# A change to a kernel

A Trainium2 kernel in Tile for eight cores. Each change is traced through the code before it is run; then its result is given, and at the end why.

## The inputs

From the reference program:

~~~python
D_MODEL = 1024
BATCH = 1
SEQ = 1024
DEPTH = 1
HEAD_DIM = 64
CONV_CH = 256
CONV_WIDTH = 31
N_Q_HEADS = 12
N_KV_HEADS = 4
Q_PER_KV = N_Q_HEADS // N_KV_HEADS
NSA_WIDTH = N_Q_HEADS * HEAD_DIM
MIX_WIDTH = CONV_CH + NSA_WIDTH
KV_WIDTH = N_KV_HEADS * HEAD_DIM
CMP_LEN = 32
CMP_STRIDE = 16
CMP_HIDDEN = 256
SEL_BLOCK = 64
SEL_TOPK = 8
WINDOW = 512
Q_BLOCK = 64
N_BRANCH = 3
FORCED_BONUS = 1000.0
D_FF = -(-8 * D_MODEL // (3 * 256)) * 256
IN_COLS = 2 * CONV_CH + NSA_WIDTH + 6 * KV_WIDTH + N_BRANCH * N_Q_HEADS
EPS = 1e-6
kernel_name = "hymba_conformer_nsa_alibi_trunk"
_drawn_inputs = setup_float32
def setup_float32(seed: int = 0) -> dict:
    key = jax.random.key(0)
    ks = jax.random.split(key, 20)
    f32 = jnp.float32
    def nrm(k, shape, scale):
        return jax.random.normal(k, shape, f32) * scale
    return {
        "x": nrm(ks[0], (BATCH, SEQ, D_MODEL), 1.0),
        "attn_norm": 1.0 + nrm(ks[1], (DEPTH, D_MODEL), 0.05),
        "w_in": nrm(ks[2], (DEPTH, D_MODEL, IN_COLS), D_MODEL ** -0.5),
        "conv_w": nrm(ks[3], (DEPTH, CONV_WIDTH, CONV_CH), CONV_WIDTH ** -0.5),
        "conv_b": nrm(ks[4], (DEPTH, CONV_CH), 0.01),
        "conv_ln_g": 1.0 + nrm(ks[5], (DEPTH, CONV_CH), 0.05),
        "conv_ln_b": nrm(ks[6], (DEPTH, CONV_CH), 0.01),
        "cmp_k_pe": nrm(ks[7], (DEPTH, CMP_LEN, HEAD_DIM), 0.1),
        "cmp_k_w1": nrm(ks[8], (DEPTH, CMP_LEN, HEAD_DIM, CMP_HIDDEN), (CMP_LEN * HEAD_DIM) ** -0.5),
        "cmp_k_w2": nrm(ks[9], (DEPTH, CMP_HIDDEN, HEAD_DIM), CMP_HIDDEN ** -0.5),
        "cmp_v_pe": nrm(ks[10], (DEPTH, CMP_LEN, HEAD_DIM), 0.1),
        "cmp_v_w1": nrm(ks[11], (DEPTH, CMP_LEN, HEAD_DIM, CMP_HIDDEN), (CMP_LEN * HEAD_DIM) ** -0.5),
        "cmp_v_w2": nrm(ks[12], (DEPTH, CMP_HIDDEN, HEAD_DIM), CMP_HIDDEN ** -0.5),
        "w_out": nrm(ks[13], (DEPTH, MIX_WIDTH, D_MODEL), MIX_WIDTH ** -0.5),
        "ffn_norm": 1.0 + nrm(ks[14], (DEPTH, D_MODEL), 0.05),
        "w_gate_up": nrm(ks[15], (DEPTH, D_MODEL, 2 * D_FF), D_MODEL ** -0.5),
        "w_down": nrm(ks[16], (DEPTH, D_FF, D_MODEL), D_FF ** -0.5),
        "final_norm": 1.0 + nrm(ks[17], (D_MODEL,), 0.05),
    }
def setup_float32(seed=0):
    import zlib
    import numpy as np
    out = dict(_drawn_inputs(seed))
    spreads = {}
    factors = {'conv_b': 8.0,
     'conv_ln_g': 2.922,
     'conv_ln_b': 21.595,
     'cmp_k_pe': 38.743,
     'cmp_v_pe': 2.899}
    for name, (base, spread) in spreads.items():
        noise = np.random.default_rng([zlib.crc32(name.encode()), seed]).standard_normal(out[name].shape)
        drawn = base * np.exp(spread * noise) if base else spread * noise
        out[name] = jnp.asarray(drawn.astype(out[name].dtype))
    for name, factor in factors.items():
        out[name] = (out[name] * factor).astype(out[name].dtype)
    return out
def setup_inputs():
    return {k: jnp.asarray(v).astype(jnp.bfloat16) for k, v in setup_float32(0).items()}
~~~

## The kernel

This version passes the check below.

~~~python
import math
import numpy as np
import ml_dtypes
from concourse import mybir
import concourse.bass as bass
from concourse.libnrt import PhysicalAddress, get_dma_mask_from_physical, logical_to_physical_core_id
A = mybir.AluOpType
AF = mybir.ActivationFunctionType
AX = mybir.AxisListType
BF = mybir.dt.bfloat16
F32 = mybir.dt.float32
P = 128
D = 1024
DFF = 2816
NEG = -1e30
G8 = [list(range(8))]
NHC = 22
NCH = 11
def input_shard_spec():
    return {}
def _slopes():
    def p2(m):
        s = 2.0 ** (-8.0 / m)
        return [s ** (i + 1) for i in range(m)]
    return np.asarray(p2(8) + p2(16)[0::2][:4], dtype=np.float32)
def _bf(a):
    return np.ascontiguousarray(np.asarray(a, dtype=np.float32).astype(ml_dtypes.bfloat16))
def _tables():
    sl = _slopes().reshape(4, 3)
    hi = sl.astype(ml_dtypes.bfloat16).astype(np.float32)
    lo = sl - hi
    tq = np.zeros((4, 16, 4, 3, 128), np.float32)
    for r, v in enumerate((hi, lo, hi, lo)):
        tq[:, r] = v[:, None, :, None]
    tq[:, 4] = 1.0
    tk = np.zeros((2, 64, 8, 2, 128), np.float32)
    j = np.arange(128)
    for h in range(2):
        for a in range(8):
            kt = a - 1 + h
            if kt >= 0:
                for b in range(2):
                    tk[h, 2 * kt + b, a, :, b * 64:(b + 1) * 64] = 1.0
            else:
                tk[h, 20, a] = NEG
            tk[h, 16, a] = 128.0 * kt
            tk[h, 17, a] = 128.0 * kt
            tk[h, 18, a] = j
            tk[h, 19, a] = j
    tk = tk[:, :22]
    tkc = np.zeros((64, 64), np.float32)
    tkc[16] = 16.0 * np.arange(64)
    tkc[17] = tkc[16]
    tkc[20, 63] = NEG
    q = np.arange(128)[:, None]
    k = np.arange(128)[None, :]
    caus = np.where(k <= q, 0.0, NEG)
    edge = np.where(k > q, 0.0, NEG)
    t128 = np.zeros((128, 128 + 256 + 256), np.float32)
    t128[:, :128] = np.eye(128)
    t128[:, 128:256] = caus
    t128[:, 256:384] = edge
    t128[:, 384:512] = caus.T
    t128[:, 512:] = edge.T
    th = np.zeros((2, 128, 4 * 64 + 2 * 16), np.float32)
    n = np.arange(64)[None, :]
    jb = np.arange(16)[None, :]
    for h in range(2):
        for i in range(4):
            t = 128 * (h + 2 * i) + np.arange(128)[:, None]
            th[h, :, i * 64:(i + 1) * 64] = np.where((16 * n + 31 <= t) & (n < 63), 0.0, NEG)
            if i >= 2:
                cur = t // 64
                f = np.where((jb == 0) | (jb == cur) | (jb == cur - 1), 1000.0, 0.0)
                f = np.where(jb <= cur, f, NEG)
                th[h, :, 256 + (i - 2) * 16:256 + (i - 1) * 16] = f
    hm = np.ones((8, 32, 1), np.float32)
    hm[0] = 0.0
    return dict(tq=_bf(tq.reshape(4, 16, 1536)), tk=_bf(tk.reshape(2, 22, 2048)), tkc=_bf(tkc),
                t128=_bf(t128), th=_bf(th), hm=hm)
def kernel(tc, ins, outs):
    nc = tc.nc
    out = outs[0]
    T = {k: nc.inline_tensor(v, name="tbl_" + k) for k, v in _tables().items()}
    V, S, PE, SY, GP = nc.vector, nc.scalar, nc.tensor, nc.sync, nc.gpsimd
    a_pid = S.partition_id()
    a_half = a_pid % 2
    v_pid = V.partition_id()
    v_half = v_pid % 2
    x2d = ins["x"][0]
    win = ins["w_in"][0]
    from contextlib import ExitStack
    es = ExitStack()
    with es:
        cst = es.enter_context(tc.sbuf_pool(name="cst", bufs=1))
        ps = es.enter_context(tc.psum_pool(name="ps", bufs=1))
        def s1(shape, dt=F32):
            return ps.tile(shape, dt, name="s1", tag="s1", bufs=2, padded_shape=None)
        def s2(shape, dt=F32):
            return ps.tile(shape, dt, name="s2", tag="s2", bufs=2)
        def cv(shape, dt=F32):
            return ps.tile(shape, dt, name="cv", tag="cv", bufs=1)
        def trp(shape, dt=BF):
            return ps.tile(shape, dt, name="trp", tag="trp", bufs=2)
        def unit(tag, n, name, dt=BF):
            return cst.tile([P, n], dt, name=name, tag=tag)
        def G(i, name):
            return unit(f"G{i}", 4096, name)[:]
        wout = cst.tile([P, 8, 1024], BF, name="wout", tag="wout")
        kaug = cst.tile([P, 8, 2, 128], BF, name="kaug")
        vaug = [cst.tile([P, 8, 65], BF, name=f"vaug{b}") for b in range(2)]
        qa = [cst.tile([P, 4, 3, 128], BF, name=f"qa{b}") for b in range(2)]
        kcaug = cst.tile([P, 64], BF, name="kcaug")
        vc = cst.tile([64, 64], BF, name="vc")
        gates = cst.tile([P, 4, 9], F32, name="gates")
        t128 = cst.tile([P, 640], BF, name="t128")
        th = cst.tile([P, 288], BF, name="th")
        ident = t128[:, 0:128]
        mQ = t128[:, 128:384].rearrange("p (m k) -> p m k", m=2)
        mT = t128[:, 384:640].rearrange("p (m k) -> p m k", m=2)
        xo = cst.tile([P, D], BF, name="xo")
        cola = cst.tile([8, 128], BF, name="cola")
        colsrc = cst.tile([106, 128], BF, name="colsrc")
        gan = cst.tile([P, 8], F32, name="gan")
        cols = cst.tile([P, 106], F32, name="cols")
        mixT = cst.tile([P, 8, 128], BF, name="mixT")
        gfin = cst.tile([P, D], BF, name="gfin")
        hT = cst.tile([P, 8, 160], BF, name="hT")
        hm = cst.tile([32, 1], F32, name="hm")
        cb = cst.tile([1, 256], BF, name="cb")
        onesr = cst.tile([1, 128], BF, name="onesr")
        w2 = cst.tile([P, 2, 2, 64], BF, name="w2")
        rC = cst.tile([P, 2, 8, 64], BF, name="rC")
        sC = unit("rO", 1536, "sC")[:, 0:1024].rearrange("p (s k u) -> p s k u", s=8, k=2)
        def v3(ap, a):
            return ap.rearrange("p (a f) -> p a f", a=a)
        wB = v3(G(0, "wB"), 8)
        def cut(lo, hi, c0, c1):
            return win[lo * 128:hi * 128, c0:c1].rearrange("(k p) f -> p k f", p=P)
        S.dma_start(out=xo[:], in_=x2d[bass.ds(a_pid * 128, 128), :])
        S.dma_start(out=t128[:, 0:128], in_=T["t128"][:, 0:128])
        S.dma_start(out=cola[:], in_=ins["attn_norm"][0].rearrange("(a b) -> a b", b=128))
        for kk in range(2):
            SY.dma_start(out=wB[:, kk * 4:kk * 4 + 4, 0:256], in_=cut(kk * 4, kk * 4 + 4, 1792, 2048))
            SY.dma_start(out=wB[:, kk * 4:kk * 4 + 4, 256:512], in_=cut(kk * 4, kk * 4 + 4, 2304, 2560))
        sy_pid = SY.partition_id()
        sy_half = sy_pid % 2
        sy_g = (sy_pid >> 1).with_bounds(min_val=0, max_val=3)
        wV = v3(G(1, "wV"), 8)
        wA = v3(G(2, "wA"), 8)
        w1 = [G(3 + i, f"w1{i}").rearrange("p (j f) -> p j f", j=16) for i in range(2)]
        wC = v3(G(7, "wC"), 8)
        diag = [G(8 + i, f"diag{i}")[:, 0:31 * 128].rearrange("p (k f) -> p k f", k=31) for i in range(2)]
        wQ = v3(unit("D0", 6144, "wQ")[:], 8)
        sQ = unit("D1", 6144, "sQ")[0:64, 0:3072].rearrange("p (s r u) -> p s r u", s=8, r=3)
        rQ = unit("D2", 6144, "rQ")[0:64, 0:3072].rearrange("p (s r u) -> p s r u", s=8, r=3)
        xhh = G(10, "xhh")
        xw = [xhh[:, 1040:2064].rearrange("p (k f) -> p k f", k=2), xhh[:, 0:1040].rearrange("p (k f) -> p k f", k=2)]
        sV = xhh[:, 2064:3160].rearrange("p (s f) -> p s f", s=8)
        dsc = unit("D3", 2048, "accpcs", F32)
        rV = dsc[:, 768:1536].bitcast(BF)[:, 0:1233].rearrange("p (s f) -> p s f", s=9)
        xh, hh = xhh[0:32, 0:1024], xhh[0:32, 1024:2048]
        wg = cst.tile([P, 8, 36], BF, name="wg")
        p1 = tc.sbuf_pool(name="p1", bufs=1)
        p1p = p1.__enter__()
        ss = cst.tile([P, 2], F32, name="ss")
        zt = cst.tile([P, 128], BF, name="zt")
        V.memset(zt[:], 0.0)
        eps = cst.tile([P, 1], F32, name="eps")
        V.memset(eps[:], 1e-6)
        ones = cst.tile([P, 128], BF, name="ones")
        V.memset(ones[:], 1.0)
        scr = cst.tile([P, 2], F32, name="scr")
        S.activation(scr[:, 0:1], eps[:], AF.Sqrt)
        def warm(n, tl=None, after=None):
            if n:
                wp = tl([P, 4, 128]) if tl else ps.tile([P, 4, 128], F32, name="wp", tag="po", bufs=1)
                for _ in range(n):
                    w_ = PE.matmul(wp[:], zt[:], zt[:].unsqueeze(1).to_broadcast([P, 4, 128]), start=True, stop=True)
                    if after is not None:
                        dep(w_, after, "keep the array clocked while the exchange is under way")
        warm(13)
        GP.memset(ss[:, 1:2], 1.0)
        V.memset(kaug[64:128], 0.0)
        V.memset(kaug[96:98], 1.0)
        GP.memset(qa[0][64:128], 0.0)
        GP.memset(qa[1][64:128], 0.0)
        SY.dma_start(out=xh, in_=x2d[bass.ds((sy_pid * 128 + 992) % 1024, 32), :])
        SY.dma_start(out=hm[:], in_=T["hm"][bass.ds(sy_pid, 1)].rearrange("a p o -> (a p) o"))
        for kk in range(4):
            SY.dma_start(out=wQ[:, kk * 2:kk * 2 + 2], in_=cut(kk * 2, kk * 2 + 2, 512, 1280))
        SY.dma_start(out=kaug[64:86].rearrange("p a b c -> p (a b c)"),
                     in_=T["tk"][bass.ds(sy_half, 1)].rearrange("a p f -> (a p) f"))
        for b in (1, 0):
            SY.dma_start(out=qa[b][80:96].rearrange("p a b c -> p (a b c)"),
                         in_=T["tq"][bass.ds(sy_g, 1)].rearrange("a p f -> (a p) f"))
        gatedA = []
        for kk in range(4):
            gatedA.append(SY.dma_start(out=wA[:, kk * 2:kk * 2 + 2], in_=cut(kk * 2, kk * 2 + 2, 1280, 1792)))
        SY.dma_start(out=t128[:, 128:], in_=T["t128"][:, 128:])
        GP.dma_start(out=colsrc[44:106], in_=ins["conv_w"][0].rearrange("k (c f) -> (k c) f", f=128))
        GP.dma_start(out=colsrc[0:8], in_=ins["ffn_norm"][0].rearrange("(a b) -> a b", b=128))
        GP.dma_start(out=colsrc[8:10], in_=ins["conv_ln_g"][0].rearrange("(a b) -> a b", b=128))
        GP.dma_start(out=colsrc[10:12], in_=ins["conv_ln_b"][0].rearrange("(a b) -> a b", b=128))
        GP.dma_start(out=colsrc[12:28], in_=ins["cmp_k_pe"][0].rearrange("(a l) d -> a (l d)", l=2))
        GP.dma_start(out=colsrc[28:44], in_=ins["cmp_v_pe"][0].rearrange("(a l) d -> a (l d)", l=2))
        gatedV = []
        for kk in range(2):
            gatedV.append(SY.dma_start(out=wV[:, kk * 4:kk * 4 + 4, 0:256], in_=cut(kk * 4, kk * 4 + 4, 2048, 2304)))
            gatedV.append(SY.dma_start(out=wV[:, kk * 4:kk * 4 + 4, 256:512], in_=cut(kk * 4, kk * 4 + 4, 2560, 2816)))
        gatedV.append(SY.dma_start(out=wg[:], in_=cut(0, 8, 2816, 2852)))
        gated = []
        for i, nm in enumerate(("cmp_k_w1", "cmp_v_w1")):
            for kk in range(4):
                gated.append(SY.dma_start(out=w1[i][:, kk * 4:kk * 4 + 4],
                             in_=ins[nm][0][kk * 8:kk * 8 + 8].rearrange("(j two) d h -> (two d) j h", two=2)))
        for i, nm in enumerate(("cmp_k_w2", "cmp_v_w2")):
            SY.dma_start(out=w2[:, i], in_=ins[nm][0].rearrange("(t p) d -> p t d", p=P))
        SY.dma_start(out=th[:], in_=T["th"][bass.ds(sy_half, 1)].rearrange("a p f -> (a p) f"))
        SY.dma_start(out=kcaug[64:128], in_=T["tkc"][:, :])
        SY.dma_start(out=cb[:], in_=ins["conv_b"][:, :])
        gatedC = gated[4:]
        for kk in range(4):
            gatedC.append(SY.dma_start(out=wC[:, kk * 2:kk * 2 + 2], in_=cut(kk * 2, kk * 2 + 2, 0, 512)))
        later = []
        for kk in range(4):
            later.append(SY.dma_start(out=wout[:, 2 * kk:2 * kk + 2],
                                      in_=ins["w_out"][0][kk * 256:(kk + 1) * 256].rearrange("(k p) f -> p k f", p=P)))
        later.append(SY.dma_start(out=gfin[:], in_=ins["final_norm"][None, :].to_broadcast([P, D])))
        def dep(after, before, why):
            tc.add_manual_dep(after.ins, before.ins.name,
                              mybir.DependencyInfo(mybir.DependencyClass.Sync, mybir.DependencyReason.DATA), reason=why)
        for b in range(2):
            GP.memset(vaug[b][:, :, 64:65], 1.0)
        GP.memset(onesr[:], 1.0)
        GP.memset(vc[:], 0.0)
        GP.memset(kcaug[0:64], 0.0)
        I32 = mybir.dt.int32
        def rstd4_newton(dst, var):
            w = cst.tile([P, 4], F32, name="nw")
            a_, t_, b_ = w[:, 0:1], w[:, 1:2], w[:, 2:3]
            V.tensor_scalar(a_, var, 1e-6, None, A.add)
            V.tensor_scalar(t_.bitcast(I32), a_.bitcast(I32), 1, None, A.logical_shift_right)
            V.tensor_scalar(dst.bitcast(I32), t_.bitcast(I32), -1, 0x5F3759DF, A.mult, A.add)
            V.tensor_scalar(b_, a_, 0.25, None, A.mult)
            for sc in (a_, b_):
                V.scalar_tensor_tensor(t_, dst, sc, dst, A.mult, A.mult)
                V.scalar_tensor_tensor(dst, t_, -3.0, dst, A.add, A.mult)
        def rstd_of(dst, ss, n):
            S.activation(dst, ss, AF.Sqrt, scale=1.0 / D, bias=eps[0:n])
            V.reciprocal(dst, dst)
        rs = cst.tile([P, 2], F32, name="rs")
        h = p1p.tile([P, D], BF, name="h")
        sq = p1p.tile([P, D], BF, name="sq")
        S.activation(sq[:], xo[:], AF.Square, accum_out=ss[:, 0:1])
        S.activation(hh, xh, AF.Square, accum_out=ss[0:32, 1:2])
        tp = trp([P, 8])
        PE.transpose(tp[:], cola[:], ident[0:8, 0:8])
        V.tensor_copy(gan[:], tp[:])
        rstd_of(rs[:, 0:1], ss[:, 0:1], P)
        V.tensor_scalar(h[:], xo[:], rs[:, 0:1], None, A.mult)
        def transposed(dst, src, gain):
            for z, tl in enumerate((trp, s1)):
                tp = tl([P, 4, 128], BF)
                for k in range(4):
                    PE.transpose(tp[:, k], src[:, (4 * z + k) * 128:(4 * z + k + 1) * 128], ident)
                V.tensor_tensor(dst[:, 4 * z:4 * z + 4], tp[:],
                                gain[:, 4 * z:4 * z + 4].unsqueeze(2).to_broadcast([P, 4, 128]), A.mult)
        transposed(hT[:, :, 32:160], h, gan)
        warm(3)
        rstd_of(rs[0:32, 1:2], ss[0:32, 1:2], 32)
        V.tensor_scalar(hh, xh, rs[0:32, 1:2], hm[:, 0:1], A.mult, A.mult)
        S.activation(scr[0:32, 1:2], rs[0:32, 1:2], AF.Exp, scale=0.0)
        def halo():
            tp = trp([P, 8, 32])
            for k in range(8):
                PE.transpose(tp[:, k], hh[:, k * 128:(k + 1) * 128], ident[0:32, 0:32])
            V.tensor_tensor(hT[:, :, 0:32], tp[:], gan[:].unsqueeze(2).to_broadcast([P, 8, 32]), A.mult)
        def hTo(k):
            return hT[:, k, 32:160]
        sK = p1p.tile([64, 8, 2, 128], BF, name="sK")
        rK = p1p.tile([64, 9, 2, 128], BF, name="rK")
        GP.memset(rK[:, 0:1], 0.0)
        GP.memset(rV[:, 0:1], 0.0)
        def a2a(dst, src, pat, stream, **kw):
            with tc.collective(replica_groups=G8, shared_outs=[dst], sems=1, stream=stream) as cc:
                (recv,) = cc.sems
                inc = cc.remote_dma_broadcast_einops(dst, src, remote_sem=recv, **{kw.get("kind", "rearrange"): pat})
                cc.wait_inc(recv, inc, acquire=[dst])
        def evac(i, dst, src, scale=None):
            if i == 0:
                return V.tensor_copy(dst, src) if scale is None else V.tensor_scalar(dst, src, scale, None, A.mult)
            return S.copy(dst, src) if scale is None else S.activation(dst, src, AF.Copy, scale=scale)
        pks = [s1([P, 2, 128]) for _ in range(2)]
        for kk in range(2):
            for t in range(2):
                for b in range(2):
                    for k in range(4 * kk, 4 * kk + 4):
                        PE.matmul(pks[t][:, b], wB[:, k, b * 256 + t * 128:b * 256 + (t + 1) * 128], hTo(k),
                                  start=(k == 0 and b == 0), stop=(k == 7 and b == 1))
        for t in range(2):
            for gh in range(2):
                g0 = 4 * t + 2 * gh
                ke = evac(t, sK[:, g0:g0 + 2].rearrange("p h b u -> p h (b u)"),
                          pks[t][gh * 64:(gh + 1) * 64].rearrange("p b u -> p (b u)").unsqueeze(1)
                          .to_broadcast([64, 2, 256]))
        a2a(rK[:, 1:9], sK[:], "R p S b u -> S p R b u", "k")
        sQv = sQ.rearrange("p (g h) r u -> p g h r u", h=2)
        pqs = [s2([P, 3, 128]) for _ in range(2)]
        for kk in range(4):
            for z in range(2):
                for t in range(3):
                    for k in range(2 * kk, 2 * kk + 2):
                        PE.matmul(pqs[z][:, t], wQ[:, k, (3 * z + t) * 128:(3 * z + t + 1) * 128], hTo(k),
                                  start=(k == 0 and t == 0), stop=(k == 7 and t == 2))
        for z in range(2):
            for e in range(6):
                hd = 6 * z + e
                qe = evac(z, sQv[:, hd // 3, :, hd % 3, :],
                          pqs[z][(e % 2) * 64:(e % 2) * 64 + 64, e // 2].unsqueeze(1).to_broadcast([64, 2, 128]), 0.125)
        a2a(rQ, sQ, "R p S r u -> S p R r u", "q")
        mis = unit("D0", 6144, "mis")
        pcT = mis[0:64, 2048:3584].rearrange("p (a f) -> p a f", a=12)
        sO = mis[:, 3584:5120].rearrange("p (s f) -> p s f", s=8)
        halo()
        def align_q(b, e, half):
            src = rQ.rearrange("p (i h) r u -> p i h (r u)", h=2)[:, :, bass.ds(half, 1), :].rearrange("p i h f -> p (i h) f")
            (e.tensor_copy if b else e.copy)(qa[b][0:64].rearrange("p i r u -> p i (r u)"), src)
        V.tensor_copy(kaug[0:64].rearrange("p a b c -> p a (b c)"),
                      rK[:].rearrange("p a b c -> p a (b c)")[:, bass.ds(v_half, 8), :])
        align_q(1, V, v_half)
        tp = trp([P, 106])
        PE.transpose(tp[:], colsrc[:], ident[0:106, 0:106])
        V.tensor_copy(cols[:], tp[:])
        cwh = cst.tile([P, 62], F32, name="cwh")
        V.tensor_scalar(cwh[:], cols[:, 44:106], 0.5, None, A.mult)
        cwv = cwh[:].rearrange("p (k c) -> p c k", c=2)
        pcs2 = [trp([P, 2, 128], F32) for _ in range(2)]
        for kk in range(4):
            for t in range(2):
                for kind in range(2):
                    for k in range(2 * kk, 2 * kk + 2):
                        PE.matmul(pcs2[t][:, kind], wA[:, k, kind * 256 + t * 128:kind * 256 + (t + 1) * 128], hTo(k),
                                  start=(k == 0 and kind == 0), stop=(k == 7 and kind == 1))
        for t in range(2):
            pc = pcs2[t]
            pcv = pc[:].rearrange("p k (u two) -> p (k u) two", two=2)
            for gh in range(2):
                for par in range(2):
                    g0 = 4 * t + 2 * gh
                    ce = evac(1, sC[par * 64:(par + 1) * 64, g0:g0 + 2].rearrange("p h k u -> p h (k u)"),
                              pcv[gh * 64:(gh + 1) * 64, :, par].unsqueeze(1).to_broadcast([64, 2, 128]))
        a2a(rC[:], sC, "R p S k u -> S p k R u", "c")
        for xs, ev_ in ((gatedA, ke), (gatedV, qe), (gated[:4], ce)):
            for x in xs:
                dep(x, ev_, "bulk weights after the exchanges")
        def align_v(b):
            return S.copy(vaug[b][:, :, 0:64], rV[:, bass.ds(a_half, 8), b * 64:(b + 1) * 64])
        align_q(0, S, a_half)
        def align_gates():
            V.tensor_copy(gates[:], rV[:, 1:9, 128:137].rearrange("p (i h) f -> p i h f", h=2)[:, :, bass.ds(v_half, 1), :]
                          .rearrange("p i h f -> p (i h) f"))
            S.activation(gates[:], gates[:], AF.Tanh, scale=0.5)
            V.tensor_scalar(gates[:], gates[:], 0.5, 0.5, A.mult, A.add)
        gv = gates[:].rearrange("p i (r b) -> p i r b", b=3)
        p1.__exit__(None, None, None)
        def build_diags(lo, hi):
            for n_ in range(lo, hi):
                ct, k0 = n_ // 8, n_ % 8 * 4
                kn = min(4, 31 - k0)
                dep(GP.tensor_tensor(diag[ct][:, k0:k0 + kn], ident.unsqueeze(1).to_broadcast([P, kn, 128]),
                                     cwv[:, ct, k0:k0 + kn].unsqueeze(2).to_broadcast([P, kn, 128]), A.mult),
                    ce, "exchanges before the diagonals")
        wgu = [G(c, f"wgu{c}").rearrange("p (k u f) -> p k u f", k=8, u=2) for c in range(NCH)]
        atc = tc.sbuf_pool(name="at", bufs=1, reuse_waits="tile")
        at = atc.__enter__()
        def wgu_load(t, c):
            for u in range(2):
                later.append(SY.dma_start(out=t[:, :, u],
                             in_=ins["w_gate_up"][0][:, u * DFF + c * 256:u * DFF + (c + 1) * 256]
                             .rearrange("(k p) f -> p k f", p=P)))
        def proj_v():
            pg = ps.tile([P, 36], F32, name="pg", tag="po", bufs=1)
            for k in range(8):
                mm = PE.matmul(pg[:], hTo(k), wg[:, k], start=(k == 0), stop=(k == 7))
                if k == 0:
                    dep(mm, first["mm"], "scores of the first unit come first")
            yield
            sVv = sV.rearrange("p (g h) f -> p g h f", h=2)
            S.copy(sVv[:, :, :, 128:137],
                   pg[:].rearrange("p (g f) -> p g f", g=4).unsqueeze(2).to_broadcast([P, 4, 2, 9]))
            for gh in range(2):
                pv_ = s2([P, 2, 2, 64])
                for k in range(8):
                    mm = PE.matmul(pv_[:], hTo(k), wV[:, k].rearrange("p (b g f) -> p g b f", b=2, g=4)[:, 2 * gh:2 * gh + 2],
                              start=(k == 0), stop=(k == 7))
                    if k == 0:
                        dep(mm, first["mm"], "scores of the first unit come first")
                    if k == 3:
                        yield
                yield
                ve = S.copy(sVv[:, gh * 2:gh * 2 + 2, :, 0:128],
                            pv_[:].rearrange("p g b f -> p g (b f)").unsqueeze(2).to_broadcast([P, 2, 2, 128]))
            a2a(rV[:, 1:9], sV, "R p S f -> S p R f", "v")
            for x in gatedC:
                dep(x, ve, "bulk weights after the exchanges")
            build_diags(6, 16)
            yield
        first = {}
        pev = cols[:, 12:44].rearrange("p (k z j) -> p k z j", k=2, z=2)
        for z in range(2):
            dep(GP.tensor_copy(xw[z][:, :, 504 + 8 * z:512 + 8 * z], pev[:, :, z]), ce, "exchange first")
        build_diags(0, 6)
        def load_xw():
            rCf = rC[:].rearrange("p k r u -> p k (r u)")
            V.tensor_copy(xw[0][:, :, 0:504], rCf[:, :, 0:504])
            V.tensor_copy(xw[1][:, :, 0:512], rCf)
        def compress(kind):
            if kind == 0:
                load_xw()
            yield
            pH = s1([P, 2, 64])
            for t in range(2):
                for j in range(16):
                    PE.matmul(pH[:, t], w1[kind][:, j, t * 128:(t + 1) * 128],
                              xw[j // 8][:, kind, j:j + 63 * 8 + 1:8], start=(j == 0), stop=(j == 15))
                    if j == 7:
                        yield
                yield
            hp = at.tile([P, 2, 64], F32, name="hp", tag="hp", bufs=1)
            eh = at.tile([P, 2, 64], F32, name="eh", tag="eh", bufs=1)
            hs = at.tile([P, 2, 64], BF, name="hs", tag="hs", bufs=1)
            V.tensor_copy(hp[:, :, 63:64], pH[:, :, 63:64])
            V.tensor_tensor(hp[:, :, 0:63], pH[:, :, 0:63], hp[:, :, 63:64].to_broadcast([P, 2, 63]), A.add)
            S.activation(eh[:, :, 0:63], hp[:, :, 0:63], AF.Tanh, scale=0.5)
            V.scalar_tensor_tensor(hs[:, :, 0:63], eh[:, :, 0:63], 1.0, hp[:, :, 0:63], A.add, A.mult)
            yield
            pkc = s1([64, 64])
            if kind == 0:
                for t in range(2):
                    PE.matmul(pkc[:, 0:63], w2[:, 0, t], hs[:, t, 0:63], start=(t == 0), stop=(t == 1))
                S.activation(kcaug[0:64, 0:63], pkc[:, 0:63], AF.Copy, scale=0.5)
            else:
                for t in range(2):
                    PE.matmul(pkc[0:63, :], hs[:, t, 0:63], w2[:, 1, t], start=(t == 0), stop=(t == 1))
                S.activation(vc[0:63], pkc[0:63, :], AF.Copy, scale=0.5)
            yield
        yTs = []
        def conv_a():
            yT = at.tile([P, 2, 160], BF, name="yT")
            ev = at.tile([P, 2, 160], F32, name="ev")
            puw = [cv([P, 2, 160]), s2([P, 2, 160])]
            for t in range(4):
                for k in range(8):
                    PE.matmul(puw[t // 2][:, t % 2], wC[:, k, t * 128:(t + 1) * 128], hT[:, k, :],
                              start=(k == 0), stop=(k == 7))
                    if k == 3:
                        yield
                yield
            S.activation(ev[:], puw[1][:], AF.Tanh, scale=0.5)
            V.scalar_tensor_tensor(yT[:], ev[:], 1.0, puw[0][:], A.add, A.mult)
            yield
            yTs.append(yT)
        def conv_b():
            yT = yTs[0]
            pcv_ = cv([P, 256])
            for ct in range(2):
                o_ = pcv_[:, ct * 128:(ct + 1) * 128]
                for k in range(31):
                    PE.matmul(o_, yT[:, ct, 2 + k:130 + k], diag[ct][:, k], start=(k == 0), stop=False)
                    if k % 8 == 7:
                        yield
                PE.matmul(o_, onesr[:], cb[:, ct * 128:(ct + 1) * 128], start=False, stop=True)
            bst = at.tile([P, 6], F32, name="bst")
            mv = at.tile([P, 2], F32, name="mv")
            crs = at.tile([P, 1], F32, name="crs")
            V.bn_stats(bst[:], pcv_[:])
            V.bn_aggr(mv[:], bst[:])
            rstd4_newton(crs[:], mv[:, 1:2])
            yn = at.tile([P, 256], BF, name="yn")
            V.tensor_scalar(yn[:], pcv_[:], mv[:, 0:1], crs[:, 0:1], A.subtract, A.mult)
            yTs.append(yn)
        conv_silu = []
        def conv_c():
            yn = yTs[1]
            tp = trp([P, 2, 128])
            for ct in range(2):
                PE.transpose(tp[:, ct], yn[:, ct * 128:(ct + 1) * 128], ident)
            lnh = at.tile([P, 4], F32, name="lnh")
            V.tensor_scalar(lnh[:, 0:2], cols[:, 8:10], 0.125, None, A.mult)
            V.tensor_scalar(lnh[:, 2:4], cols[:, 10:12], 0.5, None, A.mult)
            yl = at.tile([P, 2, 128], F32, name="yl")
            ye = at.tile([P, 2, 128], F32, name="ye")
            for ct in range(2):
                th_ = S.activation(ye[:, ct], tp[:, ct], AF.Tanh, scale=lnh[:, ct:ct + 1], bias=lnh[:, 2 + ct:3 + ct])
            for ct in range(2):
                S.activation(yl[:, ct], tp[:, ct], AF.Identity, scale=lnh[:, ct:ct + 1], bias=lnh[:, 2 + ct:3 + ct])
            conv_silu.append(lambda: V.scalar_tensor_tensor(mixT[:, 0:2], ye[:], 1.0, yl[:], A.add, A.mult))
            return th_
        acc = dsc[:, 0:768].rearrange("p (i f) -> p i f", i=4)
        pT = {}
        def tiles_of(br, i):
            return list(range(0 if br == 0 else max(0, 2 * i - 3), 2 * i + 2))
        def pass1(br, i):
            tl = tiles_of(br, i)
            nchk = (len(tl) + 3) // 4
            mx = at.tile([P, 3, 2], F32, name="mx", tag="mx", bufs=3)
            for r in range(3):
                for c in range(nchk):
                    sub = tl[c * 4:c * 4 + 4]
                    pt = s1([P, 512])
                    w = len(sub) * 128
                    masks = [(2 * i + 1, 0)] + ([(2 * i - 3, 1)] if br == 1 and 2 * i - 3 >= 0 else [])
                    masks = [(a, m) for a, m in masks if a in sub]
                    mm = PE.matmul(pt[:, 0:w], qa[br][:, i, r], kaug[:, sub[0]:sub[-1] + 1, br],
                                   start=True, stop=(not masks))
                    for mi, (a, m) in enumerate(masks):
                        o0 = (a - sub[0]) * 128
                        PE.matmul(pt[:, o0:o0 + 128], ident, mQ[:, m], start=False, stop=(mi == len(masks) - 1))
                    V.tensor_reduce(mx[:, r, c:c + 1], pt[:, 0:w], AX.X, A.max)
                    first["mm"] = mm
                    yield
            if nchk == 2:
                m1 = at.tile([P, 3], F32, name="m1", tag="m1", bufs=2)
                V.tensor_tensor(m1[:], mx[:, :, 0], mx[:, :, 1], A.max)
                m1 = m1[:]
            else:
                m1 = mx[:, :, 0]
            nm = at.tile([P, 3, 2], BF, name="nm", tag="nm", bufs=3)
            V.tensor_scalar(nm[:, :, 0], m1, -1.0, None, A.mult)
            V.scalar_tensor_tensor(nm[:, :, 1], m1, -1.0, nm[:, :, 0], A.mult, A.subtract)
            yield
            tp = trp([2, 3, 128])
            for r in range(3):
                PE.transpose(tp[:, r], nm[:, r], ident)
            S.copy(qa[br][96:98, i], tp[:])
        def pass2(br, i):
            tl = tiles_of(br, i)
            pt_ = at.tile([P, 8, 384], BF, name="pT", tag="pT", bufs=2)
            pT[(br, i)] = pt_
            for z, a in enumerate(tl):
                m = 0 if a == 2 * i + 1 else (1 if br == 1 and a == 2 * i - 3 else None)
                p2_ = s2([P, 384])
                PE.matmul(p2_[:], kaug[:, a, br], qa[br][:, i].rearrange("p r u -> p (r u)"),
                          start=True, stop=(m is None))
                if m is not None:
                    PE.matmul(p2_[:].rearrange("p (r u) -> p r u", r=3), ident,
                              mT[:, m].unsqueeze(1).to_broadcast([P, 3, 128]), start=False, stop=True)
                S.activation(pt_[:, z], p2_[:], AF.Exp)
                if z % 2:
                    yield
        def gate_bc(i, b):
            return gv[:, i, :, b]
        seen = [0] * 4
        fin = []
        def contribute(i, src, coef, last):
            seen[i] += 1
            bc = coef.unsqueeze(2).to_broadcast([P, 3, 64])
            if seen[i] == 1:
                V.tensor_tensor(acc[:, i].rearrange("p (r f) -> p r f", r=3), src, bc, A.mult)
                return
            tmp = at.tile([P, 192], F32, name="tmpo", tag="tmpo", bufs=2)
            V.tensor_tensor(tmp[:].rearrange("p (r f) -> p r f", r=3), src, bc, A.mult)
            if seen[i] == 2:
                GP.tensor_tensor(acc[:, i], acc[:, i], tmp[:], A.add)
            else:
                fin.append((V if last else GP).tensor_tensor(
                    sO.rearrange("p (i h) f -> p i h f", h=2)[:, i], tmp[:].unsqueeze(1).to_broadcast([P, 2, 192]),
                    acc[:, i].unsqueeze(1).to_broadcast([P, 2, 192]), A.add))
        def pv(br, i):
            tl = tiles_of(br, i)
            pt_ = pT[(br, i)]
            po = s1([P, 3, 65]) if (br, i) == units[-1] else ps.tile([P, 3, 65], F32, name="po", tag="po", bufs=1)
            for r in range(3):
                for z, a in enumerate(tl):
                    PE.matmul(po[:, r], pt_[:, z, r * 128:(r + 1) * 128], vaug[br][:, a],
                              start=(z == 0), stop=(z == len(tl) - 1))
                yield
            cf = at.tile([P, 3], F32, name="cf", tag="cf", bufs=2)
            V.reciprocal(cf[:], po[:, :, 64])
            V.tensor_tensor(cf[:], cf[:], gate_bc(i, 1 if br == 0 else 2), A.mult)
            contribute(i, po[:, :, 0:64], cf[:], (br, i) == units[-1])
        pcbs = []
        aligned = []
        def align_vs():
            align_v(1)
            align_gates()
            last_al = align_v(0)
            aligned.append(last_al)
            for x in later:
                dep(x, last_al, "bulk loads after the first exchanges")
            yield
        def cmp_scores():
            cm = at.tile([P, 12], F32, name="cm")
            scs = []
            for hf in range(2):
                sc = (cv, s2)[hf]([P, 6, 64])
                scs.append(sc)
                for z in range(2):
                    i = hf * 2 + z
                    for r in range(3):
                        PE.matmul(sc[:, z * 3 + r], qa[1][:, i, r], kcaug[:], start=True, stop=False)
                        PE.matmul(sc[:, z * 3 + r], ident, th[:, i * 64:(i + 1) * 64], start=False, stop=True)
                    yield
                V.tensor_reduce(cm[:, hf * 6:hf * 6 + 6], sc[:], AX.X, A.max)
                yield
            V.tensor_scalar(cm[:], cm[:], -1e20, None, A.max)
            yield
            pcs = dsc[:, 768:1536].rearrange("p (a n) -> p a n", n=64)
            for hf in range(2):
                hs_ = slice(hf * 6, hf * 6 + 6)
                V.tensor_tensor(pcs[:, hs_], scs[hf][:], cm[:, hs_].unsqueeze(2).to_broadcast([P, 6, 64]), A.subtract)
                yield
            S.activation(pcs, pcs, AF.Exp)
            cs = at.tile([P, 12], F32, name="cs")
            V.tensor_reduce(cs[:], pcs, AX.X, A.add)
            yield
            V.tensor_scalar(cs[:], cs[:], 1e-30, None, A.max)
            yield
            V.reciprocal(cs[:], cs[:])
            yield
            GP.tensor_tensor(pcs, pcs, cs[:].unsqueeze(2).to_broadcast([P, 12, 64]), A.mult)
            yield
            pcb = at.tile([P, 12, 64], BF, name="pcb")
            GP.tensor_copy(pcb[:], pcs)
            yield
            pv4 = pcs.rearrange("p (i r) n -> p i r n", r=3)
            ph = at.tile([P, 2, 64], F32, name="ph")
            V.tensor_tensor(ph[:], pv4[:, 2:4, 0], pv4[:, 2:4, 1], A.add)
            yield
            V.tensor_tensor(ph[:], ph[:], pv4[:, 2:4, 2], A.add)
            yield
            imp = at.tile([P, 2, 16], F32, name="imp")
            V.tensor_reduce(imp[:], ph[:].rearrange("p i (j e) -> p i j e", e=4), AX.X, A.add)
            yield
            V.tensor_tensor(imp[:, :, 1:16], imp[:, :, 1:16], ph[:, :, 3:60:4], A.add)
            yield
            V.tensor_tensor(imp[:], imp[:], th[:, 256:288].rearrange("p (i j) -> p i j", i=2), A.add)
            yield
            t8 = at.tile([P, 2, 8], F32, name="t8")
            rep = at.tile([P, 2, 16], F32, name="rep")
            sb = at.tile([P, 2, 16], BF, name="sb")
            for i in range(2):
                V.max(t8[:, i], imp[:, i])
                V.match_replace(rep[:, i], t8[:, i], imp[:, i], -3e30)
            V.tensor_tensor(rep[:], rep[:], imp[:], A.is_equal)
            yield
            V.tensor_scalar(sb[:], rep[:], NEG, None, A.mult)
            yield
            tp = trp([16, 2, 128])
            for i in range(2):
                PE.transpose(tp[:, i], sb[:, i], ident)
            for i in range(2):
                V.tensor_copy(qa[0][64:80, 2 + i], tp[:, i].unsqueeze(1).to_broadcast([16, 3, 128]))
            pcbs.append(pcb)
        def cmp_pv():
            pcb = pcbs[0]
            for hf in range(2):
                tp = trp([64, 6, 128])
                for z in range(6):
                    PE.transpose(tp[:, z], pcb[:, hf * 6 + z], ident)
                S.copy(pcT[:, hf * 6:hf * 6 + 6], tp[:])
                yield
            for hf in range(2):
                po = trp([P, 6, 64], F32)
                for z in range(6):
                    PE.matmul(po[:, z], pcT[:, hf * 6 + z], vc[:], start=True, stop=True)
                for z in range(2):
                    contribute(2 * hf + z, po[:, 3 * z:3 * z + 3], gate_bc(2 * hf + z, 0), False)
                yield
        units = [(1, 1), (1, 2), (1, 3), (0, 1), (0, 0), (0, 3), (0, 2), (1, 0)]
        class Fill:
            def __init__(self, g):
                self.g = g
            def step(self):
                if self.g is not None:
                    try:
                        next(self.g)
                    except StopIteration:
                        self.g = None
            def drain(self):
                while self.g is not None:
                    self.step()
        NB = 7
        for c in range(NB):
            wgu_load(wgu[c], c)
        def chain(*fs):
            for f in fs:
                yield from f()
        def weave(fill, nf, *gens):
            gens = [g for g in gens if g[0] is not None]
            rnd = 0
            while gens:
                for g in list(gens):
                    if rnd < g[1]:
                        continue
                    try:
                        next(g[0])
                    except StopIteration:
                        gens.remove(g)
                for _ in range(nf):
                    fill.step()
                rnd += 1
        U = len(units)
        fc, fv = Fill(chain(proj_v, lambda: compress(0), align_vs, cmp_scores, lambda: compress(1), conv_a)), None
        weave(fc, 0, (pass1(*units[0]), 0))
        weave(fc, 0, (pass1(*units[1]), 0))
        for _ in range(6):
            fc.step()
        for ui in range(U + 1):
            if ui == 1:
                while not aligned:
                    fc.step()
            if ui == 3:
                while not pcbs:
                    fc.step()
            if ui == 6:
                fc.drain()
            weave(fc, 2 if ui < 3 else 1,
                  (pass1(*units[ui + 2]) if ui + 2 < U else None, 0),
                  (pass2(*units[ui]) if ui < U else None, 0),
                  (pv(*units[ui - 1]) if ui >= 1 else None, 0),
                  (cmp_pv() if ui == 6 else None, 2))
        Fill(conv_b()).drain()
        rO = unit("rO", 1536, "rO")[:].rearrange("p (s f) -> p s f", s=8)
        a2a(rO, sO, "R p S f -> S p R f", "o")
        conv_tanh = conv_c()
        atc.__exit__(None, None, None)
        later.clear()
        for c in range(NB, NCH):
            wgu_load(wgu[c], c)
        wdt = []
        for c, n in ((0, 6), (1, 6), (2, 6), (3, 4)):
            wd = v3(unit(f"D{c}", n * 1024, f"wd{c}")[:], n)
            for z in range(n):
                wdt.append(wd[:, z])
            for z in range(0, n, 2):
                later.append(SY.dma_start(out=wd[:, z:z + 2],
                             in_=ins["w_down"][0][(c * 6 + z) * 128:(c * 6 + z + 2) * 128, :]
                             .rearrange("(k p) f -> p k f", p=P)))
        at = es.enter_context(tc.sbuf_pool(name="ff", bufs=1, reuse_waits="tile"))
        oc = at.tile([P, 4, 192], BF, name="oc")
        ocp = V.tensor_copy(oc[:], rO.rearrange("p (g h) f -> p g h f", h=2)[:, :, bass.ds(v_half, 1), :]
                      .rearrange("p g h f -> p (g h) f"))
        for x in later:
            dep(x, ocp, "rest of the weights after the exchange")
        ocf = oc[:].rearrange("p g f -> p (g f)")
        x2 = at.tile([P, D], F32, name="x2")
        sq2 = at.tile([P, D], BF, name="sq2")
        fs = at.tile([P, 7], F32, name="fs")
        frs = at.tile([P, 2], F32, name="frs")
        def rstd2(dst, s0, s1_):
            a_ = at.tile([P, 1], F32, name="sa", tag="sa", bufs=2)
            V.tensor_scalar(a_[:], s0, 1.0 / D, 1e-6, A.mult, A.add)
            S.activation(dst, s1_, AF.Sqrt, scale=1.0 / D, bias=a_[:])
            V.reciprocal(dst, dst)
        def preload_sqrt():
            dep(S.activation(fs[:, 4:5], eps[:], AF.Sqrt), conv_tanh, "one change of function table")
        preload_sqrt()
        x2b = at.tile([P, D], BF, name="x2b")
        rsb = at.tile([P, 128], F32, name="rsb")
        pxs = [s2([P, 512]), s2([P, 512])]
        warm(11, s1, fin[-1])
        for z, tl in enumerate((trp, s1)):
            tp = tl([P, 3, 128], BF)
            for t in range(3):
                PE.transpose(tp[:, t], ocf[:, (3 * z + t) * 128:(3 * z + t + 1) * 128], ident)
            evac(0, mixT[:, 2 + 3 * z:5 + 3 * z], tp[:])
        h2T = at.tile([P, 8, 128], BF, name="h2T")
        conv_silu[0]()
        def w_out(f, ks):
            for k in ks:
                PE.matmul(pxs[f][:], mixT[:, k], wout[:, k, f * 512:(f + 1) * 512], start=(k == 2), stop=(k == 1))
        w_out(0, (2, 3, 4, 5, 6, 7))
        w_out(1, (2, 3))
        w_out(0, (0, 1))
        w_out(1, (4, 5, 6, 7, 0, 1))
        for f in range(2):
            fl = slice(f * 512, (f + 1) * 512)
            V.tensor_tensor(x2b[:, fl], pxs[f][:], xo[:, fl], A.add)
            S.activation(sq2[:, fl], x2b[:, fl], AF.Square, accum_out=fs[:, f:f + 1])
            if f == 0:
                def half(z):
                    tp = trp([P, 4, 128])
                    for k in range(4):
                        PE.transpose(tp[:, k], x2b[:, (4 * z + k) * 128:(4 * z + k + 1) * 128], ident)
                    V.tensor_tensor(h2T[:, 4 * z:4 * z + 4], tp[:],
                                    cols[:, 4 * z:4 * z + 4].unsqueeze(2).to_broadcast([P, 4, 128]), A.mult)
                half(0)
        half(1)
        rstd2(frs[:, 0:1], fs[:, 0:1], fs[:, 1:2])
        for f in range(2):
            fl = slice(f * 512, (f + 1) * 512)
            V.tensor_tensor(x2[:, fl], pxs[f][:], xo[:, fl], A.add)
        dg = at.tile([P, 2, 128], BF, name="dg")
        V.tensor_scalar(dg[:, 0], ident, frs[:, 0:1], None, A.mult)
        V.scalar_tensor_tensor(dg[:, 1], ident, frs[:, 0:1], dg[:, 0], A.mult, A.subtract)
        def rstd_rows():
            rb = ps.tile([P, 128], F32, name="rb", tag="po", bufs=1)
            for z in range(2):
                PE.matmul(rb[:], ones[:], dg[:, z], start=(z == 0), stop=(z == 1))
            S.copy(rsb[:], rb[:])
        act = at.tile([P, NHC, 128], BF, name="act")
        for c in range(NCH):
            pgu = s1([P, 2, 2, 128])
            for k0, kn in (((0, 4), (4, 4)) if c == 0 else ((0, 8),)):
                for u in range(2):
                    for z in range(2):
                        for k in range(k0, k0 + kn):
                            PE.matmul(pgu[:, u, z], wgu[c][:, k, u, z * 128:(z + 1) * 128], h2T[:, k],
                                      start=(k == 0 and (c > 0 or u + z == 0)),
                                      stop=(k == 7 and (c > 0 or u + z == 2)))
            if c == 0:
                rstd_rows()
            gg = at.tile([P, 4, 128], F32, name="gg", tag="gg", bufs=2)
            V.tensor_tensor(gg[:], pgu[:].rearrange("p u z t -> p (u z) t"),
                            rsb[:].unsqueeze(1).to_broadcast([P, 4, 128]), A.mult)
            S.activation(gg[:, 0:2], gg[:, 0:2], AF.Silu)
            V.tensor_tensor(act[:, 2 * c:2 * c + 2], gg[:, 2:4], gg[:, 0:2], A.mult)
        preload_src = gg
        S.activation(fs[:, 4:5], preload_src[:, 0, 0:1], AF.Sqrt, scale=0.0, bias=eps[:])
        x3 = at.tile([P, D], F32, name="x3")
        yo = x2b
        for gi, (c0, c1) in enumerate(((0, 512), (512, 768), (768, 1024))):
            fl = slice(c0, c1)
            pd = (s2, s2, cv)[gi]([P, c1 - c0])
            for k in range(NHC):
                PE.matmul(pd[:], act[:, k], wdt[k][:, fl], start=(k == 0), stop=(k == NHC - 1))
            V.tensor_tensor(x3[:, fl], pd[:], x2[:, fl], A.add)
            S.activation(sq2[:, fl], x3[:, fl], AF.Square, accum_out=fs[:, (2, 3, 5)[gi]:(2, 3, 5)[gi] + 1])
            if gi < 2:
                GP.tensor_tensor(x3[:, fl], x3[:, fl], gfin[:, fl], A.mult)
        V.tensor_tensor(fs[:, 6:7], fs[:, 2:3], fs[:, 3:4], A.add)
        rstd2(frs[:, 1:2], fs[:, 6:7], fs[:, 5:6])
        S.activation(yo[:, 256:512], x3[:, 256:512], AF.Copy, scale=frs[:, 1:2])
        for q in (0, 2):
            ql = slice(q * 256, (q + 1) * 256)
            V.tensor_scalar(yo[:, ql], x3[:, ql], frs[:, 1:2], None, A.mult)
        V.scalar_tensor_tensor(yo[:, 768:], x3[:, 768:], frs[:, 1:2], gfin[:, 768:], A.mult, A.mult)
        rY = wout
        rYq = [wout[:].rearrange("p k f -> p (k f)")[:, q * 2048:(q + 1) * 2048].rearrange("p (r f) -> p r f", r=8)
               for q in range(4)]
        NQ = 8
        qls = [slice(q * 256, (q + 1) * 256) for q in range(4)]
        chunks = [(rYq[q][64 * z:64 * z + 64], yo[64 * z:64 * z + 64, qls[q]], slice(64 * z, 64 * z + 64), qls[q])
                  for q in range(4) for z in range(2)]
        for q, ql in enumerate(qls):
            (SY if q % 2 == 0 else S).dma_start(out=out[0, 0:128, ql], in_=yo[:, ql])
        with tc.collective(replica_groups=G8, shared_outs=[rY[:]], sems=NQ, stream="y") as cc:
            recv = list(cc.sems)
            for arm in tc.SwitchCoreId([mybir.EngineType.Pool, mybir.EngineType.SP, mybir.EngineType.Activation]):
                me = arm.logical % 8
                node = arm.node_id_4
                def mask_of(r):
                    return get_dma_mask_from_physical(logical_to_physical_core_id(arm.logical - me + r, node),
                                                      logical_to_physical_core_id(arm.logical - me, node))
                if me == 0:
                    cc.wait_entry_barrier(synchronizes=[rY[:]])
                    for n_, (dst, _, _, _) in enumerate(chunks):
                        cc.wait_inc(recv[n_], sum(mask_of(r).bit_count() for r in range(1, 8)), acquire=[dst])
                    for n_, (dst, _, rows, ql) in enumerate(chunks):
                        (SY if n_ % 2 == 0 else S).dma_start(
                            out=out[0, 128:1024, ql].rearrange("(r p) f -> p r f", p=P)[rows], in_=dst[:, 1:8])
                else:
                    root = PhysicalAddress.from_phys(logical_to_physical_core_id(arm.logical - me, node), node_id=node)
                    for n_, (dst, src, _, _) in enumerate(chunks):
                        cc.remote_dma(dst[:, me], src, remote_sem=recv[n_], dma_engine_mask=mask_of(me),
                                      pid=root.pnc, routing_id=root.rid)
~~~

## The check

Each version is built for the chip and then run in the instruction-level simulator with its race detector on. The run must end, and the outputs must be finite and agree with the reference within bounds. A version can fail by a data race, a semaphore race, a deadlock, NaN or inf, wrong values, a read of memory that it has not written, or a refusal by the build. The simulator fills memory that was never written with NaN and refuses most reads of bytes that still belong to an earlier tile. Tile gives a tile its slot at its first write; tiles of one tag take their slots in the order in which the code first writes them, while other ready work may be reordered; a deadlock over slots is found when the kernel is built.

## Change 1, to the kernel above

~~~diff
--- before.py
+++ after.py
@@ -124,6 +124,8 @@
         gan = cst.tile([P, 8], F32, name="gan")
         cols = cst.tile([P, 106], F32, name="cols")
         mixT = cst.tile([P, 8, 128], BF, name="mixT")
+        yl = cst.tile([P, 2, 128], F32, name="yl")
+        ye = cst.tile([P, 2, 128], F32, name="ye")
         gfin = cst.tile([P, D], BF, name="gfin")
         hT = cst.tile([P, 8, 160], BF, name="hT")
         hm = cst.tile([32, 1], F32, name="hm")
@@ -489,8 +491,6 @@
             lnh = at.tile([P, 4], F32, name="lnh")
             V.tensor_scalar(lnh[:, 0:2], cols[:, 8:10], 0.125, None, A.mult)
             V.tensor_scalar(lnh[:, 2:4], cols[:, 10:12], 0.5, None, A.mult)
-            yl = at.tile([P, 2, 128], F32, name="yl")
-            ye = at.tile([P, 2, 128], F32, name="ye")
             for ct in range(2):
                 th_ = S.activation(ye[:, ct], tp[:, ct], AF.Tanh, scale=lnh[:, ct:ct + 1], bias=lnh[:, 2 + ct:3 + ct])
             for ct in range(2):
@@ -765,9 +765,10 @@
             tp = tl([P, 3, 128], BF)
             for t in range(3):
                 PE.transpose(tp[:, t], ocf[:, (3 * z + t) * 128:(3 * z + t + 1) * 128], ident)
+            if z == 0:
+                dep(conv_silu[0](), ocp, "the exchanged rows first")
             evac(0, mixT[:, 2 + 3 * z:5 + 3 * z], tp[:])
         h2T = at.tile([P, 8, 128], BF, name="h2T")
-        conv_silu[0]()
         def w_out(f, ks):
             for k in ks:
                 PE.matmul(pxs[f][:], mixT[:, k], wout[:, k, f * 512:(f + 1) * 512], start=(k == 2), stop=(k == 1))
~~~

### Trace

1. Hunks in order.
 - Hunk 1: adds `yl` and `ye`, [P, 2, 128] F32 (1024 B each per partition), to pool `cst`, bufs=1, default tags.
 - Hunk 2: removes the same two tiles from pool `at` inside `conv_c`.
 - Hunk 3: moves `conv_silu[0]()` from after the two-trip transpose loop into trip z=0, between the PE transposes and `evac`, and adds a Sync edge from `ocp` to it.

2. Names. `conv_c` now finds `ye` and `yl` in the enclosing `kernel`. No line of `conv_c` assigns them, and no later line of `kernel` rebinds them (`yo`, `yn`, `yT` and `ql` are other names). The stored lambda sees the same tiles. Both names bind before `conv_tanh = conv_c()`.

3. Are all bytes written before the read? Trips ct=0,1 of `S.activation(ye[:, ct], tp[:, ct], AF.Tanh, ...)` fill columns 0-127 and 128-255 of `ye`. The Identity loop does the same for `yl`. The lambda reads `ye[:]` and `yl[:]`, so every byte is covered. The ScalarE-to-VectorE edge is a tracked read after write, for which Tile emits the wait.

4. Space: `cst` lives to the end, so it adds to pool `ff`. Could 2048 B overflow? Summing per partition, rounded to 32 B:
 - G0-G10: 11 × 8192 = 90112; `wout` 16384: 106496.
 - `kaug` 4096, `vaug` 2112, `qa` 6144, `kcaug` and `vc` 256, `gates` 160: 119264.
 - `t128` 1280, `th` 576, `xo` 2048, `cola` and `colsrc` 512, `gan` 32, `cols` 448: 124160.
 - `mixT` and `gfin` 4096, `hT` 2560, `hm` 32, `cb` 512, `onesr` 256, `w2` 512, `rC` 2048, `rO` 3072: 137248.
 - D0-D2 36864, D3 8192, `wg` 576: 182880.
 - `ss`, `eps`, `scr`, `nw`, `rs` 160, `zt` and `ones` 512, `cwh` 256: 183808.

5. Pools above `cst`, one after another:
 - `p1`: 2048 + 2048 + 4096 + 4608 = 12800.
 - `at`: about 20.5 KB after the removal, of which `pT` is 12288.
 - `ff`: `oc` 1536, `x2` 4096, `sq2` 2048, `fs`/`frs`/`sa` 128, `x2b` 2048, `rsb` 512, `h2T` 2048, `dg` 512, `act` 5632, `gg` 4096, `x3` 4096 = 26752.
 The peak was 183808 + 26752 = 210560 and becomes 212608. The Trainium skill's SBUF page gives 224 KiB less a 16 KiB descriptor scratch, 208 KiB = 212992. That leaves 384 B. It fits on this count; any builder-owned constants are not printed and would have to exceed 384 B.

6. Lifetime across pools. `atc.__exit__` follows `conv_c`, and the lambda runs after `ff` opens. Formerly `yl` and `ye` were `at` tiles still read at that point, so `ff` tiles over them had to wait. Now they are `cst` tiles with tags of their own, sharing no slot. No release waits on them in pool `at`, and nothing overwrites them.

7. The manual edge. `scalar_tensor_tensor` is the lambda's value, so `dep` receives an instruction with `.ins`, as `fin.append` relies on for the similar operations. Can the edge close a cycle? `ocp` reads `rO` and writes `oc`; `rO` comes from the "o" exchange of `sO`. Neither depends on `ye`, `yl` or `mixT`. `ocp` also precedes the lambda in the trace, so a wait on its completion can be met as long as nothing that `ocp` waits for depends on the lambda.

8. PSUM slots in the moved region. At z=0, `tp = trp([P, 3, 128], BF)` is written by three transposes. The lambda then writes only `mixT[:, 0:2]`, and `evac(0, ...)` reads `tp`. The lambda touches no PSUM, so no slot release hangs on it. `conv_c`'s own `trp` tile is freed by its ScalarE reads, which do not wait for VectorE. At z=1 `tl` is `s1` and the branch is skipped, so the lambda runs exactly once.

9. Consumers and legality. `w_out` reads `mixT[:, 0]` and `[:, 1]` in `w_out(0, (0, 1))`, traced after the loop. The write is `mixT[:, 0:2]`, while the evacuations write columns 2-4 and 5-7: disjoint. The reads follow the moved write in the trace, so the tracked dependency stands. Inputs `ye` (F32), `yl` (F32) and output BF are unchanged, all starting at partition 0, so the two SBUF inputs share a quadrant. The arithmetic is the same.

10. Weighing: no race, stale read or cycle was found. The riskiest point is space, 212608 B of about 208 KiB. The riskiest moved access is the late read of `ye` and `yl`, closed by their home in `cst`. The forecast is a pass, with a build refusal for space as the main remaining risk.

Verdict before the run: it passes the check (chance of passing: 80 in 100).

### Result

The version passed the check.

## Why change 1 passed

A near version deadlocked:

~~~text
concourse.bass_interp.DeadlockException: Deadlock detected!
Core 0, ins I-1363, BassTilePoolBoundary (release boundary of pool at) from kernel.py::728 deadlocked waiting for instruction I-1417, InstTensorScalarPtr from kernel.py::498 to complete in instruction I-1363
Core 0, ins I-1363, BassTilePoolBoundary (release boundary of pool at) from kernel.py::728 deadlocked waiting for instruction I-6897, BassTileRelease from test.py::544 to start in instruction I-1363
Core 0, ins I-1363, BassTilePoolBoundary (release boundary of pool at) from kernel.py::728 deadlocked waiting for instruction I-6898, BassTileRelease from test.py::544 to start in instruction I-1363
[cut]
~~~

From that version to this one:

~~~diff
--- before.py
+++ after.py
@@ -125,4 +125,6 @@
         cols = cst.tile([P, 106], F32, name="cols")
         mixT = cst.tile([P, 8, 128], BF, name="mixT")
+        yl = cst.tile([P, 2, 128], F32, name="yl")
+        ye = cst.tile([P, 2, 128], F32, name="ye")
         gfin = cst.tile([P, D], BF, name="gfin")
         hT = cst.tile([P, 8, 160], BF, name="hT")
@@ -490,6 +492,4 @@
             V.tensor_scalar(lnh[:, 0:2], cols[:, 8:10], 0.125, None, A.mult)
             V.tensor_scalar(lnh[:, 2:4], cols[:, 10:12], 0.5, None, A.mult)
-            yl = at.tile([P, 2, 128], F32, name="yl")
-            ye = at.tile([P, 2, 128], F32, name="ye")
             for ct in range(2):
                 th_ = S.activation(ye[:, ct], tp[:, ct], AF.Tanh, scale=lnh[:, ct:ct + 1], bias=lnh[:, 2 + ct:3 + ct])
~~~

The place most likely to break is the pair `dep(conv_silu[0](), ocp, "the exchanged rows first")` and `atc.__exit__(None, None, None)`. The lambda's `V.scalar_tensor_tensor(mixT[:, 0:2], ye[:], 1.0, yl[:], A.add, A.mult)` must now wait for `ocp`, which is traced after pool `at` closes and after `ff` opens.

In the near version `ye` and `yl` were `at` tiles. The message shows the "release boundary of pool at" (I-1363) waiting for I-1417, an InstTensorScalarPtr from the lambda's line, and for two BassTileRelease instructions, likely those of `ye` and `yl`. So the pool could not close before the lambda ran, while the lambda waited for `ocp`, which comes after the boundary. How `ocp` in turn waits on the boundary is not in the printed lines; likely `oc`, or work ordered behind the boundary, needs it.

`yl = cst.tile(...)` and `ye = cst.tile(...)` remove that link. `cst` stays open to the end, so the boundary has no reader of its tiles left beyond `ocp`, and the edge runs only forward: `sO`, the "o" exchange, `rO`, `ocp`, lambda, `mixT`, `w_out`. The rule, from the message and the code: a pool's boundary waits for the last reader of its tiles, so that reader must not wait for work behind the boundary.

On a chip. No chip run of this version is shown, and a pass in the simulator leaves that open.

The trace in hindsight. The forecast was right. Step 6 decided it: it saw that `yl` and `ye`, formerly `at` tiles "still read at that point", now sit in `cst`, so "No release waits on them in pool `at`". Step 7 checked the new edge for a cycle through `rO` and `sO`. Neither step joined the two: that the same edge with `at` tiles would lock the boundary was not stated. In the kernel before the change the late lambda also read `at` tiles; what protected it was the absence of any edge from `ocp`.

The space sums of steps 4 and 5 recount to 183808, 26752 and 212608, of about 208 KiB. One clause of step 8 is false: the ScalarE reads that free `conv_c`'s `trp` tile do wait for VectorE, since they take scale and bias from `lnh`, which `V.tensor_scalar` writes. They do not wait for the lambda, so the step's conclusion stands. The pass settles the space doubt of step 5. The figure "about 20.5 KB" for `at` was an estimate and decided nothing.

To carry over. When a manual dependency makes an instruction wait for work traced after a pool's exit, check that none of its operands is a tile of that pool; if one is, the pool's boundary can wait for that instruction while the instruction waits for work behind the boundary.
